# A change to a kernel

A Trainium2 kernel in Tile. Each change is traced through the code before it is run; then its result is given, and at the end why.

## The inputs

From the reference program:

~~~python
D_MODEL = 1024
BATCH = 1
SEQ = 2048
DEPTH = 1
N_HEADS = 16
N_KV_HEADS = 4
HEAD_DIM = 64
ATTN_WIDTH = N_HEADS * HEAD_DIM
KV_WIDTH = N_KV_HEADS * HEAD_DIM
WINDOW = 128
BLOCK = 128
REL_BUCKETS = 32
REL_MAX_DIST = 128
NEG_INF = -1e30
HYENA_WIDTH = 1024
HYENA_ORDER = 2
SHORT_CONV = 3
FILTER_EMB = 33
FILTER_HIDDEN = 64
DECAY_FAST = 0.3
DECAY_SLOW = 1.5
DECAY_TARGET = 1e-2
N_BRANCHES = 2
SPLIT_SIZES = (ATTN_WIDTH, KV_WIDTH, KV_WIDTH, ATTN_WIDTH,
               (HYENA_ORDER + 1) * HYENA_WIDTH, HYENA_WIDTH, N_BRANCHES * D_MODEL)
IN_COLS = ATTN_WIDTH + 2 * KV_WIDTH + ATTN_WIDTH + (HYENA_ORDER + 1) * HYENA_WIDTH + HYENA_WIDTH + N_BRANCHES * D_MODEL
DEEPNORM_ALPHA = (2 * DEPTH) ** 0.25
DEEPNORM_BETA = (8 * DEPTH) ** -0.25
LN_EPS = 1e-5
kernel_name = "hybrid_swa_hyena_deepnorm_encoder"
_drawn_inputs = setup_inputs
def setup_inputs(seed: int = 0) -> dict:
    key = jax.random.key(seed)
    ks = jax.random.split(key, 24)
    f32 = jnp.float32
    nrm = lambda k, shape, sc: jax.random.normal(k, shape, f32) * sc
    L_ = DEPTH
    C3 = (HYENA_ORDER + 1) * HYENA_WIDTH
    return {
        "x": nrm(ks[0], (BATCH, SEQ, D_MODEL), 1.0),
        "w_in": nrm(ks[1], (L_, D_MODEL, IN_COLS), D_MODEL ** -0.5),
        "rel_bias": nrm(ks[2], (REL_BUCKETS, N_HEADS), 0.5),
        "attn_sink": nrm(ks[3], (L_, N_HEADS), 0.5),
        "conv_w": nrm(ks[4], (L_, SHORT_CONV, C3), SHORT_CONV ** -0.5),
        "conv_b": nrm(ks[5], (L_, C3), 0.01),
        "filt_w1": nrm(ks[6], (L_, FILTER_EMB, FILTER_HIDDEN), FILTER_EMB ** -0.5),
        "filt_b1": nrm(ks[7], (L_, FILTER_HIDDEN), 0.1),
        "filt_w2": nrm(ks[8], (L_, FILTER_HIDDEN, FILTER_HIDDEN), FILTER_HIDDEN ** -0.5),
        "filt_b2": nrm(ks[9], (L_, FILTER_HIDDEN), 0.1),
        "filt_w3": nrm(ks[10], (L_, FILTER_HIDDEN, FILTER_HIDDEN), FILTER_HIDDEN ** -0.5),
        "filt_b3": nrm(ks[11], (L_, FILTER_HIDDEN), 0.1),
        "filt_w4": nrm(ks[12], (L_, FILTER_HIDDEN, 2 * HYENA_WIDTH), 0.05 * FILTER_HIDDEN ** -0.5),
        "filt_freq": 1.0 + nrm(ks[13], (L_, FILTER_HIDDEN), 0.05),
        "hyena_skip": nrm(ks[14], (L_, HYENA_WIDTH), 1.0),
        "w_branch_attn": nrm(ks[15], (L_, ATTN_WIDTH, D_MODEL), DEEPNORM_BETA * ATTN_WIDTH ** -0.5),
        "w_branch_hyena": nrm(ks[16], (L_, HYENA_WIDTH, D_MODEL), DEEPNORM_BETA * HYENA_WIDTH ** -0.5),
        "w_out": nrm(ks[17], (L_, D_MODEL, D_MODEL), DEEPNORM_BETA * D_MODEL ** -0.5),
        "ln_g": 1.0 + nrm(ks[18], (L_, D_MODEL), 0.01),
        "ln_b": nrm(ks[19], (L_, D_MODEL), 0.01),
    }
def setup_inputs(seed=0):
    import zlib
    import numpy as np
    out = dict(_drawn_inputs(seed))
    spreads = {}
    factors = {'rel_bias': 8.0,
     'attn_sink': 8.0,
     'conv_b': 31.504,
     'filt_b1': 8.0,
     'filt_b2': 7.515,
     'filt_b3': 7.564,
     'filt_freq': 8.0,
     'w_branch_attn': 4.906,
     'ln_g': 33.704,
     'ln_b': 32.981}
    for name, (base, spread) in spreads.items():
        noise = np.random.default_rng([zlib.crc32(name.encode()), seed]).standard_normal(out[name].shape)
        drawn = base * np.exp(spread * noise) if base else spread * noise
        out[name] = __import__('jax').numpy.asarray(drawn.astype(out[name].dtype))
    for name, factor in factors.items():
        out[name] = (out[name] * factor).astype(out[name].dtype)
    return out
~~~

## The kernel

This version passes the check below. Parts that the changes do not touch are left out, as marked.

~~~python
import math
from contextlib import ExitStack
import concourse.bass as bass
import concourse.tile as tile
from concourse import mybir
from concourse._compat import with_exitstack
F32 = mybir.dt.float32
F32R = mybir.dt.float32r
AF = mybir.ActivationFunctionType
ALU = mybir.AluOpType
AX = mybir.AxisListType
P = 128
S = 2048
D = 1024
NH = 16
NKV = 4
HD = 64
KT = 8
NCH = 4
CH = 512
NBLK = 16
T_Q, T_K, T_V, T_AG, T_HY, T_HG, T_BR = 0, 8, 10, 12, 20, 44, 52
FILL_N, FILL_A, FILL_GAP, FILL_B, AY = 4, 0.55, 0.09, 0.3, 6
W_RING = 5
PRE = 2
BR_AT = (range(6, 16, 2), range(0, 16, 2))
PARTS = ((0.5, 0.5, 1.0), (0.5, 0.5, 1.0))
BIGN = ("A11", "A12", "S2", "S1")
XOPS = ("A11", "A12", "S2", "S1", "S3", "A22", "S4")
XOP = dict(M1="A11", M2="A12", M3="S4", M4="A22", M5="S1", M6="S2", M7="S3")
WOP = dict(M1="B11", M2="B21", M3="B22", M4="T4", M5="T1", M6="T2", M7="T3")
TDEF = dict(T1=("B12", "B11"), T2=("B22", "T1"), T3=("B22", "B12"), T4=("B21", "T2"))
ACC = dict(M1=("Y", True), M2=("X", True), M3=("Z", False), M4=("Y", False), M5=("Z", True),
           M6=("Y", False), M7=("Y", False))
ALPHA = 2.0 ** 0.25
LN_EPS = 1e-5
MAGIC = 12582912.0
# ... lines 38 to 41 left out
def hybrid_layer_kernel(ctx: ExitStack, tc: tile.TileContext, a: dict, out: bass.AP):
    nc = tc.nc
    mm = nc.tensor.matmul
    def mmo(*args, **kw):
        tc.keep_in_program_order(nc.tensor.matmul(*args, **kw))
    def split(hi, lo, src, eng=None):
        nc.scalar.copy(out=hi, in_=src)
        return (eng or nc.vector).tensor_tensor(out=lo, in0=src, in1=hi.bitcast(F32), op=ALU.subtract)
    def raw_dma(o, i):
        nc.sync.dma_start(out=o.bitcast(F32), in_=i.bitcast(F32))
    dram = ctx.enter_context(tc.tile_pool(name="dram", bufs=1, space=bass.MemoryType.DRAM))
    const = ctx.enter_context(tc.tile_pool(name="const", bufs=1))
    ps = ctx.enter_context(tc.tile_pool(name="ps", bufs=1, space=bass.MemoryType.PSUM, reuse_waits="tile"))
# ... lines 55 to 57 left out
    def bank(k):
        if k in rota:
            turn[k] += 1
            k = rota[k][turn[k] % len(rota[k])]
        return ps.tile([P, CH], F32, name="ps_" + k, bufs=banks[k])
    zth_d = dram.tile([S, D], F32R, name="zth_d")
    ztl_d = dram.tile([S, D], F32R, name="ztl_d")
    xg_d = dram.tile([KT, P, S], F32R, name="xg_d")
    ag_d = dram.tile([KT, P, S], F32, name="ag_d")
    br_d = dram.tile([16, P, S], F32, name="br_d")
    ya_d = dram.tile([KT, P, S], F32R, name="ya_d")
    at_d = dram.tile([KT, P, S], F32, name="at_d")
    kk_d = dram.tile([NKV, P, S], F32R, name="kk_d")
    vv_d = dram.tile([NKV, P, NBLK, P], F32R, name="vv_d")
    zk_d = dram.tile([P, 32, 2, 2, CH], F32R, name="zk_d")
    gc_d = [dram.tile([P, 32, CH], F32R, name=f"gc_d{g}") for g in range(2)]
    s2_d = dram.tile([P, 32, 4, P], F32R, name="s2_d")
    ib_d = dram.tile([P, 2, 2, P], F32R, name="ib_d")
    yc_d = dram.tile([S, D], F32, name="yc_d")
    vec_d = dram.tile([NH, 512], F32, name="vec_d")
    rep_d = dram.tile([NH, P, 512], F32, name="rep_d")
    q_d = dram.tile([KT, P, S], F32R, name="q_d")
    xi_d = {n: dram.tile([P, 4, CH], F32R, name="xi_" + n) for n in XOPS}
    wi_d = {n: dram.tile([P, KT, D], F32R, name="i_" + n) for n in ("w_branch_attn", "w_out", "w_branch_hyena")}
    h_d = dram.tile([P, 64, 32], F32, name="h_d")
    ident = const.tile([P, P], F32, name="ident")
    sink = const.tile([P, NH], F32, name="sink")
    def transpose(o, i):
        return nc.tensor.transpose(out=o, in_=i, identity=ident)
    def transpose_o(o, i):
        tc.keep_in_program_order(transpose(o, i))
    def pool(name):
        return tc.tile_pool(name=name, bufs=1, reuse_waits="tile")
# ... lines 91 to 93 left out
    big = ctx.enter_context(tc.tile_pool(name="big", bufs=1, side="right", reuse_waits="tile"))
    def big_tiles(n):
        return tuple(big.tile([P, 4, CH], F32R, name=f"x{n}{p}") for p in "hl")
    def load_big(key, engs):
        wh, wl = [], []
        for i, n in enumerate(BIGN):
            h, l = big_tiles(n)
            raw_dma(l, wi_d[key][:, 2 * i:2 * i + 2].rearrange("p a (b c) -> p (a b) c", b=2))
            for k in range(4):
                split(h[:, k], l[:, k], l[:, k].bitcast(F32), engs[k % 2])
            for t, w in ((h, wh), (l, wl)):
                v = t.rearrange("p (a b) c -> p a (b c)", a=2)
                w += [v[:, 0], v[:, 1]]
        return wh, wl
    with p1:
        xpool = fx.enter_context(tc.tile_pool(name="xpool", bufs=1, side="right", reuse_waits="tile"))
        wpool = px.enter_context(tc.tile_pool(name="wpool", bufs=1, side="right", reuse_waits="tile"))
        edge = const.tile([P, 24, 2], F32, name="edge")
        gedge = const.tile([P, KT], F32, name="gedge")
        zedge = const.tile([P, KT], F32, name="zedge")
        cw = const.tile([P, 24, 4], F32, name="cw")
        def consts():
            nc.sync.dma_start(out=cw, in_=a["conv"])
            nc.sync.dma_start(out=ident, in_=a["ident"])
            nc.sync.dma_start(out=sink, in_=a["attn_sink"].partition_broadcast(P))
        xops, xparts = {}, {}
        def x_half():
            return xpool.tile([P, 2, CH], F32R, name="xq", bufs=12)
        def alloc_x():
            for n in XOPS:
                parts = [big_tiles(n)] if n in BIGN else [(x_half(), x_half()) for _ in range(2)]
                xparts[n] = parts
                xops[n] = [[t[i][:, k] for t in parts for k in range(4 // len(parts))] for i in range(2)]
        def w_raw():
            return wpool.tile([P, KT, P], F32, name="w_raw", bufs=3)
        def w_tmp():
            return wpool.tile([P, 4, P], F32, name="w_tmp", bufs=3)
        def load_x(p, c, k, dst):
            nc.sync.dma_start(out=dst, in_=a["xT"][:, 2 * p + c, k::4])
        def sums_x(k, r0, r1, tmp, engs):
            def op(i0, i1, f=ALU.subtract):
                o = tmp()
                nc.vector.tensor_tensor(out=o, in0=i0, in1=i1, op=f)
                return o
# ... lines 138 to 146 left out
        def split_x(n, k, e, src):
            h, l = xops[n]
            split(h[k], l[k], src, e)
        def sums_next(k):
            def tmp():
                return hyp[0].tile([P, CH], F32, name="xs", bufs=7)
            def op(o, i0, i1, f=ALU.subtract):
                nc.vector.tensor_tensor(out=o, in0=i0, in1=i1, op=f)
                return o
            def put(n, t):
                nc.sync.dma_start(out=xi_d[n][:, k].bitcast(F32), in_=t)
# ... lines 158 to 170 left out
        class Unit:
            def __init__(self, t0, t1, dst, done):
                self.t, self.dst, self.done = (t0, t1), dst, done
                self.raw, self.ops, self.tmp = None, {}, {}
            def load(self):
                if self.raw is None:
                    self.raw = [w_raw() for _ in range(2)]
                    for r, t in zip(self.raw, self.t):
                        nc.sync.dma_start(out=r, in_=a["w_in"][t])
            def src(self, n):
                if n[0] == "B":
                    return self.raw[int(n[2]) - 1][:, 4 * int(n[1]) - 4:4 * int(n[1])]
                if n not in self.tmp:
                    i0, i1 = (self.src(x) for x in TDEF[n])
                    self.tmp[n] = w_tmp()
                    w_sum[0].tensor_tensor(out=self.tmp[n], in0=i0, in1=i1, op=ALU.subtract)
                return self.tmp[n]
            def prep(self, m):
                self.load()
                v = self.src(WOP[m])
                h = wpool.tile([P, 4, P], F32R, name="w_h", bufs=W_RING)
                l = wpool.tile([P, 4, P], F32R, name="w_l", bufs=W_RING)
                last_split[:] = [split(h, l, v, nc.gpsimd)]
                self.ops[m] = h, l
# ... lines 195 to 237 left out
        def finish(u, m, o):
            def keep(n):
                u.tmp[n] = wpool.tile([P, CH], F32, name=n)
                nc.scalar.copy(out=u.tmp[n], in_=o)
            def add(ti, c, src, n):
                d = u.dst(ti, c)
                nc.vector.tensor_tensor(out=d, in0=src, in1=u.tmp.pop(n), op=ALU.add)
                u.done(ti, c, d)
# ... lines 246 to 260 left out
        def run(gen):
            for _ in gen:
                pass
        def write_z(tp, q, j):
            zh = hyp[0].tile([P, 4, P], F32R, name="zh", bufs=2)
            zl = hyp[0].tile([P, 4, P], F32R, name="zl", bufs=2)
            split(zh, zl, tp.rearrange("p (i c) -> p i c", i=4))
            for t_, d_ in ((zh, zth_d), (zl, ztl_d)):
                raw_dma(d_[q * CH:(q + 1) * CH, j * P:(j + 1) * P].rearrange("(i p) c -> p i c", p=P), t_)
# ... lines 270 to 272 left out
        def load_s1z(pl):
            s1z = pl.tile([P, 2, P], F32R, name="s1z")
            nc.gpsimd.dma_start(out=s1z, in_=a["c_s1z"])
            return s1z
        def z_pairs(fl, s1z, g, p0):
            gs = slice(g * CH, (g + 1) * CH)
            zt = fl.tile([P, 2, CH], F32R, name="zt", bufs=2)
# ... lines 280 to 283 left out
            for i in range(2):
# ... lines 285 to 287 left out
                zo = fl.tile([P, CH], F32, name="zo", bufs=2)
# ... lines 289 to 292 left out
        def hy_stage(p):
            base = 1024 * p
            with pool(f"hy{p}") as hy:
                hyp[0] = hy
                def raw(i):
                    t = hy.tile([P, 1026], F32, name="u", bufs=2) if i < 2 else \
                        hy.tile([P, 1025], F32, name="cv", bufs=3)
                    return t[:, 0:1024].rearrange("p (a c) -> p a c", a=2)
                def new_u(t):
                    u = hy.tile([P, 1026], F32, name="u", bufs=2)
                    if p == 0:
                        nc.gpsimd.memset(u[:, 0:2], 0.0)
                    else:
                        nc.gpsimd.tensor_copy(out=u[:, 0:2], in_=edge[:, t])
                    return u
                def conv(t, u):
                    y = hy.tile([P, 1025], F32, name="cv", bufs=3)
# ... lines 310 to 320 left out
                def z_unit(j):
                    ts, us, ys, cnt = (8 + j, 16 + j), {}, {}, [0, 0]
                    def dst(ti, c):
                        if ti not in us:
                            us[ti] = new_u(ts[ti])
                        return us[ti][:, 2 + c * CH:2 + c * CH + CH]
                    def done(ti, c, d):
# ... lines 328 to 343 left out
                        if p == 1 and j % 4 == 3:
                            tp = bank("b")
                            transpose(tp[0:4, 0:P], zedge[:, j - 3:j + 1])
                            zh = hy.tile([P, 4, P], F32R, name="zh", bufs=2)[0:4, 0]
                            zl = hy.tile([P, 4, P], F32R, name="zl", bufs=2)[0:4, 0]
# ... lines 349 to 364 left out
                def g_unit(j):
                    us, gs, x0, cnt = {}, {}, {}, [0, 0]
                    def dst(ti, c):
                        if ti == 0:
                            if 0 not in us:
                                us[0] = new_u(j)
                            return us[0][:, 2 + c * CH:2 + c * CH + CH]
                        gs[c] = hy.tile([P, CH], F32, name="gate", bufs=2)
                        return gs[c]
# ... lines 374 to 397 left out
                if p == 0:
# ... lines 399 to 413 left out
                    for k in range(4):
                        sums_x(k, r0[k], r1[k],
                               lambda: hy.tile([P, CH], F32, name="xs", bufs=7),
# ... lines 417 to 427 left out
        def ev_dst(pl):
            def dst(ti, c):
                return pl.tile([P, CH], F32, name="ev", bufs=2)
            return dst
        def store_unit(pl, t, d_, i, p, func=None):
            def done(ti, c, d):
                if func is not None:
                    nc.scalar.activation(out=d, in_=d, func=func)
                cc = 2 * p + c
                nc.sync.dma_start(out=d_[i + ti, :, cc * CH:(cc + 1) * CH].bitcast(F32), in_=d)
            return Unit(t, t + 1, ev_dst(pl), done)
        def k_unit(pl, p):
            def done(t, c, d):
                cc = 2 * p + c
                for h in range(2):
                    hr = slice(h * 64, h * 64 + 64)
                    ks = pl.tile([P, CH], F32R, name="ks", bufs=2)
                    nc.scalar.mul(out=ks[0:64], in_=d[hr], mul=0.125)
                    nc.vector.scalar_tensor_tensor(out=ks[64:128], in0=d[hr], scalar=0.125,
                                                   in1=ks[0:64].bitcast(F32), op0=ALU.mult, op1=ALU.subtract)
                    raw_dma(kk_d[2 * t + h, :, cc * CH:(cc + 1) * CH], ks)
            return Unit(T_K, T_K + 1, ev_dst(pl), done)
        def v_unit(pl, p):
            def done(t, c, d):
                cc = 2 * p + c
                tp = bank("c")
                for i in range(4):
                    transpose(tp[:, i * P:(i + 1) * P], d[:, i * P:(i + 1) * P])
                vs = pl.tile([P, 2, 4, 2, HD], F32R, name="vs")
                tpv = tp.rearrange("p (i h d) -> p h i d", i=4, h=2)
                for h in range(2):
                    split(vs[:, h, :, 0], vs[:, h, :, 1], tpv[:, h])
                    raw_dma(vv_d[2 * t + h, :, 4 * cc:4 * cc + 4], vs[:, h].rearrange("p i a d -> p i (a d)"))
            return Unit(T_V, T_V + 1, ev_dst(pl), done)
        def ag_units(pl, p, ts=range(0, KT, 2)):
            return [store_unit(pl, T_AG + t, ag_d, t, p, AF.Silu) for t in ts]
        def q_units(pl, p, ts=range(0, KT, 2)):
            return [store_unit(pl, T_Q + t, q_d, t, p) for t in ts]
        def br_units(pl, p, ts=range(0, 16, 2)):
            return [store_unit(pl, T_BR + t, br_d, t, p) for t in ts]
        def filter_mlp(fl):
            Hv = h_d.rearrange("p a b -> p (a b)")
            fv = fl.tile([P, 4], F32, name="fv")
            nc.sync.dma_start(out=fv, in_=a["filt_vec"])
            w1 = fl.tile([66, P], F32, name="w1")
            w2 = fl.tile([P, P], F32, name="w2")
            w3 = fl.tile([P, P], F32, name="w3")
# ... lines 475 to 477 left out
            for c in range(NCH):
                ft = fl.tile([66, CH], F32, name="ft", bufs=2)
                nc.sync.dma_start(out=ft, in_=a["feat"][:, c * CH:(c + 1) * CH])
                cur = ft
                for l, w in enumerate((w1, w2, w3)):
                    o = bank("a")
                    mm(o, w, cur, start=True, stop=True)
                    y = fl.tile([P, CH], F32, name="sy", bufs=2)
                    k = fl.tile([P, CH], F32, name="sk", bufs=2)
# ... lines 487 to 496 left out
                    if l < 2:
                        cur = fl.tile([P, CH], F32, name="sh", bufs=2)
                    else:
                        cur = fl.tile([P, CH], F32, name="H", bufs=2)
                    nc.scalar.activation(out=cur, in_=y, func=AF.Sin)
                nc.sync.dma_start(out=Hv[:, c * CH:(c + 1) * CH], in_=cur)
            rb = fl.tile([32, NH], F32, name="rb")
            nc.sync.dma_start(out=rb, in_=a["rel_bias"])
            oh = fl.tile([32, 512], F32, name="ft", bufs=2)
            nc.sync.dma_start(out=oh, in_=a["onehot"])
            mk = fl.tile([NH, 512], F32, name="sy", bufs=2)
# ... lines 508 to 510 left out
            vec = fl.tile([NH, 512], F32, name="sk", bufs=2)
# ... lines 512 to 515 left out
        def filter_setup(fl, wr):
            dl = fl.tile([P, D], F32, name="dl")
            nc.sync.dma_start(out=dl, in_=a["absdelta"].partition_broadcast(P))
            tn = fl.tile([P, 32], F32, name="tn")
            nc.sync.dma_start(out=tn, in_=a["tneg"])
            w4h = fl.tile([P, D], F32R, name="w4h")
            w4l = fl.tile([P, D], F32R, name="w4l")
            for g in range(2):
                gs = slice(g * CH, (g + 1) * CH)
                w4r = wr.tile([P, CH], F32, name="sy", bufs=2)
                nc.sync.dma_start(out=w4r, in_=a["filt_w4"][:, gs])
                split(w4h[:, gs], w4l[:, gs], w4r)
            s1k = fl.tile([P, 2, P], F32R, name="s1k")
            nc.gpsimd.dma_start(out=s1k, in_=a["c_s1k"])
            return dl, tn, w4h, w4l, s1k
        def filter_quads(fl, cs):
            dl, tn, w4h, w4l, s1k = cs
            def filt_quad(q):
                hs = fl.tile([P, 8, 64], F32, name="hs", bufs=2)
# ... lines 535 to 539 left out
                hh = fl.tile([P, 8, 64], F32R, name="hh")
                hl = fl.tile([P, 8, 64], F32R, name="hl")
                split(hh, hl, hs, nc.gpsimd)
                for i in range(4):
# ... lines 544 to 546 left out
                    for g in range(2):
# ... lines 548 to 552 left out
                        dc = fl.tile([P, CH], F32, name="dc", bufs=3)
                        nc.scalar.activation(out=dc, in_=dl[:, gs], func=AF.Exp, scale=tn[:, pr:pr + 1])
                        nc.vector.tensor_tensor(out=dc, in0=o, in1=dc, op=ALU.mult)
                        if pr == 0:
                            sk = fl.tile([P, CH], F32, name="ko", bufs=3)
                            nc.sync.dma_start(out=sk[0:1], in_=a["hyena_skip"][:, gs])
                            nc.vector.tensor_tensor(out=dc[0:1], in0=dc[0:1], in1=sk[0:1], op=ALU.add)
                        th = fl.tile([P, CH], F32R, name="th", bufs=3)
                        tl = fl.tile([P, CH], F32R, name="tl", bufs=3)
# ... lines 562 to 566 left out
                        ko = fl.tile([P, CH], F32, name="ko", bufs=3)
# ... lines 568 to 571 left out
        def attention(p, at, last=None):
            groups = (((0, 2), (3, 4), (5, 6)), ((7, 9), (10, 12), (13, 15)))[p]
            kvt = {}
            def load_kv(kv):
                kt, vt = [], {}
                for g, (b0, b1) in enumerate(groups):
                    k0, k1 = max(b0 - 1, 0), min(b1 + 1, NBLK - 1)
                    k_ = at.tile([P, (k1 - k0 + 1) * P], F32R, name=f"k{g}")
# ... lines 580 to 583 left out
                    v_ = at.tile([P, v1 - v0 + 1, P], F32R, name=f"v{g}")
# ... lines 585 to 593 left out
            def take(n):
                n = int(n) - taken[0]
                for _ in range(max(n, 0)):
                    next(fill, None)
                    taken[0] += 1
# ... lines 599 to 601 left out
            def setup(i):
# ... lines 603 to 606 left out
                W = (b1 - b0 + 1) * P
                tok = slice(b0 * P, b0 * P + W)
                if g == 0:
                    if qt % 2 == 0:
                        load_kv(qt // 2)
                    for h in range(2):
                        bias[2 * qt + h] = at.tile([P, 384], F32, name="bias", bufs=3)
                        nc.sync.dma_start(out=bias[2 * qt + h], in_=skew(rep_d, 2 * qt + h))
                qh = at.tile([P, 2, 384], F32R, name="qh", bufs=2)
                ql = at.tile([P, 2, 384], F32R, name="ql", bufs=2)
# ... lines 617 to 622 left out
                ag = at.tile([P, 384], F32, name="ag")
# ... lines 624 to 626 left out
            NS = len(steps)
            stages = [None] * NS
            def st_qk(s):
# ... lines 630 to 633 left out
                if n == c["b0"]:
                    c["ya"] = u["ya"] = at.tile([P, 384], F32, name="ya")
# ... lines 636 to 639 left out
                W = nk * P
# ... lines 641 to 651 left out
                for h in range(2):
                    sc = scs[h]
                    pb = at.tile([P, 386], F32, name="pb", bufs=4)
                    rm = at.tile([P, 4], F32, name="rm", bufs=6)
# ... lines 656 to 675 left out
            def st_tr(s):
# ... lines 677 to 679 left out
                for s0 in range(0, nk, 2):
# ... lines 681 to 687 left out
                    ph = at.tile([P, CH if s0 == 0 else 256], F32R, name=f"ph{s0}")
                    pl = at.tile([P, CH if s0 == 0 else 256], F32R, name=f"pl{s0}")
# ... lines 690 to 694 left out
            def st_pv(s):
# ... lines 696 to 711 left out
                tmp = at.tile([64, CH], F32, name="tmp")
# ... lines 713 to 720 left out
                if n == b1:
                    W = u["W"]
# ... lines 723 to 730 left out
                def part(x):
                    take(f0 + (total - f0) * min((s + PARTS[p][x]) / NS, 1.0))
# ... lines 733 to 782 left out
        with pool("kz1") as kz:
            g = stream(ag_units(kz, 1), mm)
            s1z = load_s1z(kz)
            for i in range(16):
                z_pairs(kz, s1z, 1, 2 * i)
                for _ in range(21):
                    next(g, None)
            run(g)
        def load_split(pl, src, engs):
            l = pl.tile([P, 2, CH], F32R, name="fl", bufs=4)
            h = pl.tile([P, 2, CH], F32R, name="fh", bufs=4)
            last_ld[:] = [nc.sync.dma_start(out=l.bitcast(F32), in_=src.bitcast(F32))]
            nc.scalar.copy(out=h, in_=l.bitcast(F32))
            for i, e in enumerate(engs):
                e.tensor_tensor(out=l[:, i], in0=l[:, i].bitcast(F32), in1=h[:, i].bitcast(F32),
                                op=ALU.subtract)
            return h, l
        mats = {}
        last_ld = []
        def mat_in(f):
            mats[f] = fa.tile([P, 4, P], F32R, name="mat", bufs=5)
            raw_dma(mats[f], s2_d[:, f])
        def fwd_in(n):
            f, g = divmod(n, 2)
            h, l = x_half(), x_half()
            last_ld[:] = [nc.sync.dma_start(out=l.bitcast(F32), in_=zk_d[:, f, g].bitcast(F32))]
            nc.scalar.copy(out=h, in_=l.bitcast(F32))
            for i, e in enumerate((nc.gpsimd if f % 2 else nc.vector, nc.gpsimd)):
                e.tensor_tensor(out=l[:, i], in0=l[:, i].bitcast(F32), in1=h[:, i].bitcast(F32), op=ALU.subtract)
            ins[n] = h, l
        def fwd(n, hl):
            f = n // 2
            h, l = hl
            m = mats[f]
            kp, zp = bank("f"), bank("f")
            for i, o in ((1, kp), (0, zp)):
                mmo(o, m[:, 0], h[:, i], start=True, stop=False)
                mmo(o, m[:, 1], h[:, i], start=False, stop=False)
                mmo(o, m[:, 0], l[:, i], start=False, stop=True)
            k = fa.tile([P, CH], F32, name="ka", bufs=2)
            nc.scalar.copy(out=k, in_=kp)
            t1 = fa.tile([P, CH], F32, name="t1", bufs=3)
            t2 = fa.tile([P, CH], F32, name="t2", bufs=3)
            lo_, hi_ = slice(0, 64), slice(64, 128)
            nc.vector.tensor_tensor(out=t1[lo_], in0=zp[lo_], in1=k[lo_], op=ALU.mult)
            nc.vector.scalar_tensor_tensor(out=t2[lo_], in0=zp[hi_], scalar=-1.0, in1=k[hi_],
                                           op0=ALU.mult, op1=ALU.mult)
            nc.vector.tensor_tensor(out=t1[hi_], in0=zp[lo_], in1=k[hi_], op=ALU.mult)
            nc.vector.tensor_tensor(out=t2[hi_], in0=zp[hi_], in1=k[lo_], op=ALU.mult)
            nc.gpsimd.tensor_tensor(out=t1, in0=t1, in1=t2, op=ALU.add)
            yh = fa.tile([P, CH], F32R, name="yh", bufs=4)
            yl = fa.tile([P, CH], F32R, name="yl", bufs=4)
            split(yh, yl, t1)
            return yh, yl
        def inv_a(n, y):
            f, g = divmod(n, 2)
            yh, yl = y
            m = mats[f]
            o = bank("b")
            mmo(o, m[:, 2], yh, start=True, stop=False)
            mmo(o, m[:, 3], yh, start=False, stop=False)
            mmo(o, m[:, 2], yl, start=False, stop=True)
            go = ff.tile([P, CH], F32, name="go", bufs=4)
            nc.scalar.copy(out=go, in_=o)
            nc.sync.dma_start(out=gc_d[g][:, f].bitcast(F32), in_=go)
        fa = None
        ff = None
        wa = []
        ins, ys = {}, {}
        def enter_fft(i):
            nonlocal fa
            if i == 0:
                px.close()
                fa = fx.enter_context(tc.tile_pool(name="fa", bufs=1, side="right", reuse_waits="tile"))
                mat_in(0)
                for n in range(PRE):
                    fwd_in(n)
                wa[:] = load_big("w_branch_attn", (nc.vector, nc.gpsimd))
            else:
                ys[i - 1] = fwd(i - 1, ins.pop(i - 1))
                fft_next(i - 1)
        def fft_next(n):
            f = n // 2
            if n + PRE < 64:
                fwd_in(n + PRE)
            if n % 2 and f + 1 < 32:
                mat_in(f + 1)
        with pool("at1") as at:
            attention(1, at, enter_fft)
    with ExitStack() as p2:
        def load_hyena(pl):
            wh = pl.tile([P, KT, D], F32R, name="b0")
            wl = pl.tile([P, KT, D], F32R, name="b1")
            yield [wh[:, k] for k in range(KT)], [wl[:, k] for k in range(KT)]
            for k in range(KT):
                raw_dma(wl[:, k], wi_d["w_branch_hyena"][:, k])
                for n in range(2):
                    ns = slice(n * CH, (n + 1) * CH)
                    split(wh[:, k, ns], wl[:, k, ns], wl[:, k, ns].bitcast(F32))
                yield
        def branch(wh, wl, yh, yl, dt_, o):
            ds = slice(dt_ * P, (dt_ + 1) * P)
            for k in range(KT):
                mm(o, wh[k][:, ds], yh[:, k], start=k == 0, stop=False)
                mm(o, wh[k][:, ds], yl[:, k], start=False, stop=False)
                mm(o, wl[k][:, ds], yh[:, k], start=False, stop=k == KT - 1)
        with pool("ff") as ff_:
            ff = ff_
            yc_v = yc_d.rearrange("(n m) c -> m n c", m=64)
            def inv_in(fb, n):
                q, g = divmod(n, 2)
                return load_split(fb, gc_d[g][8 * q:8 * q + 8].rearrange("(h a) f c -> (a f) h c", h=2),
                                  (nc.vector, nc.gpsimd))
            def inv_b(fb, n, hl):
                q, g = divmod(n, 2)
                h, l = hl
                o = bank("a")
                for hf in range(2):
                    mmo(o, ib[:, hf, 0], h[:, hf], start=hf == 0, stop=False)
                    mmo(o, ib[:, hf, 1], h[:, hf], start=False, stop=False)
                    mmo(o, ib[:, hf, 0], l[:, hf], start=False, stop=hf == 1)
                go = ff.tile([P, CH], F32, name="go", bufs=4)
                nc.scalar.copy(out=go, in_=o)
                nc.sync.dma_start(out=yc_v[4 * q:4 * q + 4, :, g * CH:(g + 1) * CH], in_=go)
            def ay_in(c, k):
                yl = ff.tile([P, 2, 256], F32R, name="ayl", bufs=AY)
                yh = ff.tile([P, 2, 256], F32R, name="ayh", bufs=AY)
                nc.sync.dma_start(out=yl.bitcast(F32),
                                  in_=ya_d[k:k + 2, :, c * 256:c * 256 + 256].rearrange("k p c -> p k c").bitcast(F32))
                split(yh, yl, yl.bitcast(F32), nc.gpsimd)
                return yh, yl
            def attn_out():
                nxt = [ay_in(0, k) for k in range(0, KT, 2)]
                for c in range(8):
                    cs = slice(c * 256, c * 256 + 256)
                    ys, nxt = nxt, []
                    for d in range(0, KT, 2):
                        g = ff.tile([P, 2, 256], F32, name="ga", bufs=2)
                        os = [bank("mm")[:, 0:256] for _ in range(2)]
                        for kp in range(4):
                            for i, o in enumerate(os):
                                ds = slice((d + i) * P, (d + i + 1) * P)
                                for k in (2 * kp, 2 * kp + 1):
                                    yh, yl = (t[:, k % 2] for t in ys[kp])
                                    mmo(o, wah[k][:, ds], yh, start=k == 0, stop=False)
                                    mmo(o, wah[k][:, ds], yl, start=False, stop=False)
                                    mmo(o, wal[k][:, ds], yh, start=False, stop=k == KT - 1)
                                if kp == 3:
                                    nc.any.tensor_copy(out=g[:, i], in_=o)
                                    if i == 1:
                                        nc.sync.dma_start(out=at_d[d:d + 2, :, cs].rearrange("k p c -> p k c"), in_=g)
                                yield
                            if c < 7 and d == KT - 2:
                                nxt.append(ay_in(c + 1, 2 * kp))
            fill = attn_out()
            drained = [0]
            def drain(frac):
                while drained[0] < frac * 256:
                    next(fill, None)
                    drained[0] += 1
            wah, wal = wa
            ib = ff.tile([P, 2, 2, P], F32R, name="ib")
            raw_dma(ib, ib_d)
            LAG = 3
            for n in range(2, 64 + LAG):
                if n < 64:
                    ys[n] = fwd(n, ins.pop(n))
                    fft_next(n)
                    drain((n - FILL_N) * FILL_A / (63 - FILL_N))
                if n >= LAG:
                    inv_a(n - LAG, ys.pop(n - LAG))
                    drain((n - FILL_N + 0.5) * FILL_A / (63 - FILL_N))
            fx.close()
            bigh = ctx.enter_context(tc.tile_pool(name="bigh", bufs=1, side="right", reuse_waits="tile"))
            with pool("fb") as fb:
                ins = {n: inv_in(fb, n) for n in range(3)}
                drain(FILL_A + FILL_GAP)
                wb = load_hyena(bigh)
                wbh, wbl = next(wb)
                for n in range(32):
                    if n % 4 == 3:
                        with tc.issue_after(last_ld[0].ins):
                            next(wb, None)
                    inv_b(fb, n, ins.pop(n))
                    if n + 3 < 32:
                        ins[n + 3] = inv_in(fb, n + 3)
                    drain(FILL_A + FILL_GAP + n * FILL_B / 31)
            fo0 = ctx.enter_context(tc.tile_pool(name="fo0", bufs=1, side="right", reuse_waits="tile"))
            def prep(c, bk="c"):
                cs = slice(c * 256, c * 256 + 256)
                yh = fo0.tile([P, KT, 256], F32R, name="yh", bufs=2)
                yl = fo0.tile([P, KT, 256], F32R, name="yl", bufs=2)
                for n in range(2):
                    ks = slice(n * 4, n * 4 + 4)
                    yc = [fo0.tile([P, CH], F32, name="yc", bufs=3) for i in range(2)]
                    for i in range(2):
                        r0 = c * 256 + i * P
                        nc.sync.dma_start(out=yc[i], in_=yc_d[r0:r0 + P, n * CH:(n + 1) * CH])
                    last_ld[:] = [nc.sync.dma_start(out=yl[:, ks].bitcast(F32),
                                                    in_=xg_d[ks, :, cs].rearrange("k p c -> p k c").bitcast(F32))]
                    for kk in range(4):
                        k = n * 4 + kk
                        tp = bank(bk)[:, 0:256]
                        for i in range(2):
                            transpose(tp[:, i * P:(i + 1) * P], yc[i][:, kk * P:(kk + 1) * P])
                        y = fo0.tile([P, 256], F32, name="yp", bufs=2)
                        nc.vector.tensor_tensor(out=y, in0=tp, in1=yl[:, k].bitcast(F32), op=ALU.mult)
                        split(yh[:, k], yl[:, k], y)
                return yh, yl
            nxt = prep(0, "b")
            drain(1.0)
            with tc.issue_after(last_ld[0].ins):
                woh, wol = load_big("w_out", (nc.gpsimd, nc.vector))
        with pool("fo") as fo:
            lng = fo.tile([P, D], F32, name="lng")
            lnb = fo.tile([P, D], F32, name="lnb")
            nc.sync.dma_start(out=lng, in_=a["ln_g"].partition_broadcast(P))
            nc.sync.dma_start(out=lnb, in_=a["ln_b"].partition_broadcast(P))
            eps = fo.tile([P, 1], F32, name="eps")
            nc.vector.memset(eps, LN_EPS)
            br_v = br_d.rearrange("(t d) p s -> p d t s", t=2)
            for c in range(8):
                cs = slice(c * 256, c * 256 + 256)
                yh, yl = nxt
                if c < 7:
                    nxt = prep(c + 1)
                mh = fo.tile([P, KT, 256], F32R, name="mh")
                ml = fo.tile([P, KT, 256], F32R, name="ml")
                for d in range(KT):
                    o = bank("mm")[:, 0:256]
                    branch(wbh, wbl, yh, yl, d, o)
                    g = fo.tile([P, 2, 256], F32, name="ga", bufs=2)
                    nc.sync.dma_start(out=g, in_=br_v[:, d, :, cs])
                    ar = fo.tile([P, 256], F32, name="ar", bufs=2)
# ... lines 1017 to 1022 left out
                for i in range(2):
                    ts = slice(i * P, (i + 1) * P)
                    row = c * 256 + i * P
                    xr = fo.tile([P, D], F32, name="xr", bufs=2)
                    nc.sync.dma_start(out=xr, in_=a["x"][row:row + P])
                    st = fo.tile([P, 2, 6], F32, name="st", bufs=2)
                    mv = fo.tile([P, 2], F32, name="mv", bufs=2)
                    sd = fo.tile([P, 1], F32, name="sd", bufs=2)
# ... lines 1031 to 1048 left out
def skew(rep, h):
    v = rep[h]
    return bass.AP(tensor=v.tensor, offset=v.offset + 127, ap=[[511, P], [1, 384]])
def _round_r(v):
    import numpy as np
    b = np.ascontiguousarray(v, np.float32).view(np.uint32).astype(np.uint64)
    b = (b + 0x7FF + ((b >> 12) & 1)) & 0xFFFFF000
    return b.astype(np.uint32).view(np.float32)
def _pair(m):
    import numpy as np
    hi = _round_r(m.astype(np.float32))
    lo = _round_r((m - hi.astype(np.float64)).astype(np.float32))
    return hi, lo
def _t5_bucket(rel):
    import numpy as np
    half, max_exact = 16, 8
    ret = (rel > 0).astype(np.int32) * half
    n = np.abs(rel)
    n_safe = np.maximum(n, 1).astype(np.float32)
    large = max_exact + (np.log(n_safe / max_exact) / math.log(128 / max_exact)
                         * (half - max_exact)).astype(np.int32)
    large = np.minimum(large, half - 1)
    return (ret + np.where(n < max_exact, n, large)).astype(np.int32)
# ... lines 1072 to 1162 left out
    def bd(w):
        w = np.asarray(w)[0]
        o = np.zeros((2 * w.shape[0], P), w.dtype)
        o[:w.shape[0], :64] = w
        o[w.shape[0]:, 64:] = w
        return o
# ... lines 1169 to 1180 left out
def kernel(**inputs):
# ... lines 1182 to 1186 left out
    for name, v in arrays.items():
        feeds[f"in_{name}_dram"] = v
        aps[name] = nc.dram_tensor(f"in_{name}_dram", v.shape, mybir.dt.from_np(v.dtype),
                                   kind="ExternalInput").ap()
    out = nc.dram_tensor("out_0_dram", (S, D), F32, kind="ExternalOutput").ap()
# ... lines 1192 to 1196 left out
~~~

## The check

Each version is built for the chip and then run in the instruction-level simulator with its race detector on. The run must end, and the outputs must be finite and agree with the reference within bounds. A version can fail by a data race, a semaphore race, a deadlock, NaN or inf, wrong values, a read of memory that it has not written, or a refusal by the build. The simulator fills memory that was never written with NaN and refuses most reads of bytes that still belong to an earlier tile. Tile gives a tile its slot at its first write; tiles of one tag take their slots in the order in which the code first writes them, while other ready work may be reordered; a deadlock over slots is found when the kernel is built.

## Change 1, to the kernel above

~~~diff
--- before.py
+++ after.py
@@ -23,6 +23,7 @@
 FILL_N, FILL_A, FILL_GAP, FILL_B, AY = 4, 0.55, 0.09, 0.3, 6
 W_RING = 5
 PRE = 2
+FILL_0 = 0.05
 BR_AT = (range(6, 16, 2), range(0, 16, 2))
 PARTS = ((0.5, 0.5, 1.0), (0.5, 0.5, 1.0))
 BIGN = ("A11", "A12", "S2", "S1")
@@ -95,16 +96,19 @@
     def big_tiles(n):
         return tuple(big.tile([P, 4, CH], F32R, name=f"x{n}{p}") for p in "hl")
     def load_big(key, engs):
-        wh, wl = [], []
+        wh, wl, ts = [], [], []
         for i, n in enumerate(BIGN):
             h, l = big_tiles(n)
             raw_dma(l, wi_d[key][:, 2 * i:2 * i + 2].rearrange("p a (b c) -> p (a b) c", b=2))
-            for k in range(4):
-                split(h[:, k], l[:, k], l[:, k].bitcast(F32), engs[k % 2])
+            ts.append((h, l))
             for t, w in ((h, wh), (l, wl)):
                 v = t.rearrange("p (a b) c -> p a (b c)", a=2)
                 w += [v[:, 0], v[:, 1]]
-        return wh, wl
+        yield wh, wl
+        for h, l in ts:
+            for k in range(4):
+                split(h[:, k], l[:, k], l[:, k].bitcast(F32), engs[k % 2])
+            yield
     with p1:
         xpool = fx.enter_context(tc.tile_pool(name="xpool", bufs=1, side="right", reuse_waits="tile"))
         wpool = px.enter_context(tc.tile_pool(name="wpool", bufs=1, side="right", reuse_waits="tile"))
@@ -800,7 +804,7 @@
         mats = {}
         last_ld = []
         def mat_in(f):
-            mats[f] = fa.tile([P, 4, P], F32R, name="mat", bufs=5)
+            mats[f] = fa.tile([P, 4, P], F32R, name="mat", bufs=4)
             raw_dma(mats[f], s2_d[:, f])
         def fwd_in(n):
             f, g = divmod(n, 2)
@@ -854,19 +858,74 @@
             if i == 0:
                 px.close()
                 fa = fx.enter_context(tc.tile_pool(name="fa", bufs=1, side="right", reuse_waits="tile"))
-                mat_in(0)
+                t = x_half().rearrange("p a (b c) -> p (a b) c", c=P)
+                raw_dma(t, s2_d[:, 0:2].rearrange("p f m c -> p (f m) c"))
+                mats[0], mats[1] = t[:, 0:4], t[:, 4:8]
                 for n in range(PRE):
                     fwd_in(n)
-                wa[:] = load_big("w_branch_attn", (nc.vector, nc.gpsimd))
+                wa.append(load_big("w_branch_attn", (nc.vector, nc.gpsimd)))
+                wa.append(next(wa[0]))
+                ay_first()
             else:
                 ys[i - 1] = fwd(i - 1, ins.pop(i - 1))
                 fft_next(i - 1)
+                next(wa[0])
+                next(wa[0])
+                drain(i * FILL_0)
         def fft_next(n):
             f = n // 2
             if n + PRE < 64:
                 fwd_in(n + PRE)
-            if n % 2 and f + 1 < 32:
+            if n % 2 and 1 <= f < 31:
                 mat_in(f + 1)
+        def ay_in(c, k):
+            yl = ff.tile([P, 2, 256], F32R, name="ayl", bufs=AY)
+            yh = ff.tile([P, 2, 256], F32R, name="ayh", bufs=AY)
+            nc.sync.dma_start(out=yl.bitcast(F32),
+                              in_=ya_d[k:k + 2, :, c * 256:c * 256 + 256].rearrange("k p c -> p k c").bitcast(F32))
+            split(yh, yl, yl.bitcast(F32), nc.gpsimd)
+            return yh, yl
+        def ay_first():
+            for i in range(2):
+                h, l = (x_half().rearrange("p a (b c) -> p (a b) c", c=256) for _ in range(2))
+                raw_dma(l, ya_d[4 * i:4 * i + 4, :, 0:256].rearrange("k p c -> p k c"))
+                for j in range(2):
+                    js = slice(2 * j, 2 * j + 2)
+                    split(h[:, js], l[:, js], l[:, js].bitcast(F32), nc.gpsimd)
+                    ay.append((h[:, js], l[:, js]))
+        def attn_out():
+            wah, wal = wa[1]
+            nxt = ay
+            for c in range(8):
+                cs = slice(c * 256, c * 256 + 256)
+                ys, nxt = nxt, []
+                for d in range(0, KT, 2):
+                    g = None
+                    os = [bank("mm")[:, 0:256] for _ in range(2)]
+                    for kp in range(4):
+                        for i, o in enumerate(os):
+                            ds = slice((d + i) * P, (d + i + 1) * P)
+                            for k in (2 * kp, 2 * kp + 1):
+                                yh, yl = (t[:, k % 2] for t in ys[kp])
+                                mmo(o, wah[k][:, ds], yh, start=k == 0, stop=False)
+                                mmo(o, wah[k][:, ds], yl, start=False, stop=False)
+                                mmo(o, wal[k][:, ds], yh, start=False, stop=k == KT - 1)
+                            if kp == 3:
+                                if g is None:
+                                    g = (ff if c else fa).tile([P, 2, 256], F32, name="ga", bufs=2)
+                                nc.any.tensor_copy(out=g[:, i], in_=o)
+                                if i == 1:
+                                    nc.sync.dma_start(out=at_d[d:d + 2, :, cs].rearrange("k p c -> p k c"), in_=g)
+                            yield
+                        if c < 7 and d == KT - 2:
+                            nxt.append(ay_in(c + 1, 2 * kp))
+        ay = []
+        fill = attn_out()
+        drained = [0]
+        def drain(frac):
+            while drained[0] < frac * 256:
+                next(fill, None)
+                drained[0] += 1
         with pool("at1") as at:
             attention(1, at, enter_fft)
     with ExitStack() as p2:
@@ -904,43 +963,6 @@
                 go = ff.tile([P, CH], F32, name="go", bufs=4)
                 nc.scalar.copy(out=go, in_=o)
                 nc.sync.dma_start(out=yc_v[4 * q:4 * q + 4, :, g * CH:(g + 1) * CH], in_=go)
-            def ay_in(c, k):
-                yl = ff.tile([P, 2, 256], F32R, name="ayl", bufs=AY)
-                yh = ff.tile([P, 2, 256], F32R, name="ayh", bufs=AY)
-                nc.sync.dma_start(out=yl.bitcast(F32),
-                                  in_=ya_d[k:k + 2, :, c * 256:c * 256 + 256].rearrange("k p c -> p k c").bitcast(F32))
-                split(yh, yl, yl.bitcast(F32), nc.gpsimd)
-                return yh, yl
-            def attn_out():
-                nxt = [ay_in(0, k) for k in range(0, KT, 2)]
-                for c in range(8):
-                    cs = slice(c * 256, c * 256 + 256)
-                    ys, nxt = nxt, []
-                    for d in range(0, KT, 2):
-                        g = ff.tile([P, 2, 256], F32, name="ga", bufs=2)
-                        os = [bank("mm")[:, 0:256] for _ in range(2)]
-                        for kp in range(4):
-                            for i, o in enumerate(os):
-                                ds = slice((d + i) * P, (d + i + 1) * P)
-                                for k in (2 * kp, 2 * kp + 1):
-                                    yh, yl = (t[:, k % 2] for t in ys[kp])
-                                    mmo(o, wah[k][:, ds], yh, start=k == 0, stop=False)
-                                    mmo(o, wah[k][:, ds], yl, start=False, stop=False)
-                                    mmo(o, wal[k][:, ds], yh, start=False, stop=k == KT - 1)
-                                if kp == 3:
-                                    nc.any.tensor_copy(out=g[:, i], in_=o)
-                                    if i == 1:
-                                        nc.sync.dma_start(out=at_d[d:d + 2, :, cs].rearrange("k p c -> p k c"), in_=g)
-                                yield
-                            if c < 7 and d == KT - 2:
-                                nxt.append(ay_in(c + 1, 2 * kp))
-            fill = attn_out()
-            drained = [0]
-            def drain(frac):
-                while drained[0] < frac * 256:
-                    next(fill, None)
-                    drained[0] += 1
-            wah, wal = wa
             ib = ff.tile([P, 2, 2, P], F32R, name="ib")
             raw_dma(ib, ib_d)
             LAG = 3
@@ -948,10 +970,10 @@
                 if n < 64:
                     ys[n] = fwd(n, ins.pop(n))
                     fft_next(n)
-                    drain((n - FILL_N) * FILL_A / (63 - FILL_N))
+                    drain(2 * FILL_0 + (n - FILL_N) * (FILL_A - 2 * FILL_0) / (63 - FILL_N))
                 if n >= LAG:
                     inv_a(n - LAG, ys.pop(n - LAG))
-                    drain((n - FILL_N + 0.5) * FILL_A / (63 - FILL_N))
+                    drain(2 * FILL_0 + (n - FILL_N + 0.5) * (FILL_A - 2 * FILL_0) / (63 - FILL_N))
             fx.close()
             bigh = ctx.enter_context(tc.tile_pool(name="bigh", bufs=1, side="right", reuse_waits="tile"))
             with pool("fb") as fb:
@@ -992,7 +1014,10 @@
             nxt = prep(0, "b")
             drain(1.0)
             with tc.issue_after(last_ld[0].ins):
-                woh, wol = load_big("w_out", (nc.gpsimd, nc.vector))
+                wo = load_big("w_out", (nc.gpsimd, nc.vector))
+                woh, wol = next(wo)
+                for _ in wo:
+                    pass
         with pool("fo") as fo:
             lng = fo.tile([P, D], F32, name="lng")
             lnb = fo.tile([P, D], F32, name="lnb")
~~~

### Trace

1. The diff, hunk by hunk.
 - Constant `FILL_0 = 0.05` is added.
 - `load_big` becomes a generator. It yields `wh, wl` after four DMAs into the `l` tiles. Then each `next` does the four `split`s of one tile pair (tags `x{n}h`, `x{n}l`, one buffer each).
 - Tag `mat` goes from 5 to 4 buffers.
 - `enter_fft(0)`: mats 0 and 1 share one `xq` tile. `wa` holds the generator and the operand lists. `ay_first()` takes four `xq` tiles.
 - `enter_fft(i>0)`: adds two `next(wa[0])` and `drain(i * FILL_0)`.
 - `fft_next`: `mat_in` only for `1 <= f < 31`.
 - `ay_in`, `attn_out`, `fill` and `drain` move ahead of `attention(1, ...)`. `g` is taken late, from `fa` for c=0 and from `ff` afterwards.
 - The drain fractions in the FFT loop are rebased on `2 * FILL_0`.
 - The `w_out` load runs its generator to the end at once.

2. Shapes of the shared mat tile. `x_half()` is [128,2,512] F32R. `"p a (b c) -> p (a b) c"` with c=128 gives [128,8,128]. `s2_d[:, 0:2]` is [128,2,4,128] and flattens to the same shape. `mats[0]` is planes 0-3 and `mats[1]` planes 4-7, and `m[:, 0]` to `m[:, 3]` index them as before. The shapes close.

3. Are all mats loaded once? mats 0 and 1 come at entry. `fft_next(1)` has f=0, so nothing is loaded. `fft_next(3)` has f=1 and loads mat 2, ahead of `fwd(4)`. `fft_next(61)` has f=30 and loads mat 31. `fft_next(63)` has f=31 and loads nothing. The set is complete.

4. Are 4 `mat` buffers enough? mat f is last read by `inv_a(2f+1)` in trip n=2f+4. At trip n=2f+1, where mat f+1 is written, f-1, f and f+1 are live: three. mat f-2 was last read in trip 2f. Closed.

5. `xq` has 12 buffers. At entry 1 (mats) + 4 (`fwd_in(0)`, `fwd_in(1)`) + 4 (`ay_first`) = 9. `fwd_in(2)` makes 11, and `fwd_in(3)` needs a 12th and a 13th. The first pair is last read by `fwd(0)`, traced before that, so two slots can come back and the live total is 11. The mats tile itself lives until `inv_a(3)` in trip 6. If slots come from a free set, as Tile's scheduler does, `fwd_in(3)` takes a slot freed by `fwd(0)` and no cycle forms. A strict rotation would have `fwd_in(3)` wait on `inv_a(3)`, behind `fwd(3)`. The free set closes this.

6. How often does `enter_fft` run? The lines of `attention` that call `last` are left out. The printed loop starts at `n = 2` with `ys[n] = fwd(n, ins.pop(n))`, and later `inv_a(0)` and `inv_a(1)` pop `ys`, so i=1 and i=2 must both have run, and a call with i=3 would pop `ins[2]` before the loop does. The calls are i = 0, 1, 2.

7. Does the generator run out? At i=0 `next(wa[0])` reaches `yield wh, wl`. Four tile pairs give four more yields. i=1 takes two and i=2 takes two, total four. No StopIteration.

8. What is split at each call? The lists are filled by `w += [v[:, 0], v[:, 1]]`, so pair A11 holds k=0,1; A12 holds k=2,3; S2 holds k=4,5; S1 holds k=6,7. At i=1 the two `next` calls split A11 and A12, so `wah[0..3]` are written and `wal[0..3]` are residues. S2's and S1's `h` tiles have no writer yet; their `l` tiles hold the raw weights from `raw_dma`.

9. How far does `drain(1 * FILL_0)` go? 0.05 * 256 = 12.8, so `drained` runs 0 to 13: thirteen steps of `attn_out`. With c=0, d=0, the order is kp outer, i inner, a yield after each i:
 - step 1: kp=0, i=0, k=0,1; step 2: kp=0, i=1.
 - steps 3, 4: kp=1, k=2,3.
 - step 5: kp=2, i=0, k=4,5: `mmo(o, wah[k][:, ds], yh, start=k == 0, stop=False)` with k=4.
 - steps 7, 8: k=6,7. Steps 9 to 13: d=2, up to kp=2, i=0, again k=4,5.
 Step 5 reads `wah[4]`, the first half of the new `xS2h` tile. Its only writer is `nc.scalar.copy(out=hi, in_=src)` inside `split`, reached by the first `next(wa[0])` of `enter_fft(2)`. Could an earlier write count? The earlier `xS2h` tile held x operands under the same tag, but `big_tiles(n)` makes a new tile, and those bytes are another tile's data. Could the scheduler move the split forward? Dependencies follow traced order: the later write becomes a write-after-read behind the matmul, not its producer. So nothing supplies the value. This is a failure on every schedule.

10. The companion fault: `wal[4]` at step 5 is written, but only by `raw_dma(l, ...)`, so it is the full weight instead of the residue. Even with a readable `h`, the sum for d=0 would be wrong. This comes with the same matmul group, after the unwritten `wah[4]` operand.

11. Operands of `ay_first`. Each `xq` tile viewed with c=256 is [128,4,256]; two tile pairs give four (yh, yl) pairs, k = 0..7 in twos. `ys[kp]` with `t[:, k % 2]` matches. `split(..., nc.gpsimd)` uses SBUF only. The columns 0:256 of `ya_d` are blocks 0 and 1; the store is in an omitted line, but `groups` covers blocks 0-6 in the first attention pass.

12. Is `ff` touched while None? By i=2, `drain(0.1)` reaches 26 steps (25.6 rounded up). Step 25 opens d=6; step 26 is kp=0, i=1 and stops at its yield, before `nxt.append(ay_in(...))`. `g` for d=0, 2, 4 comes from `fa`. The first `ff` access is at step 27, inside the `ff` pool. Closed.

13. `fa` lifetime: c=0 ends at step 32. In the loop, n=6 already asks for 0.1 + 2*0.45/59 = 0.115, or 30 steps, and 0.55 (141 steps) is reached by n=63, before `fx.close()`. Closed. The bank map behind `bank("mm")` beside attention is left out, so that place stays open.

14. `w_out`: `next(wo)` and then the for loop complete all splits before `pool("fo")`. Closed.

15. Weighing. The certain fault, met first, is step 9: the thirteen steps drained at i=1 cross k=4..7 while only k=0..3 have been split, so a TensorE matmul takes a stationary operand from a tile nothing has written. The raw `wal` values are second. A builder that turns the unwritten tile's missing slot into a cycle would show a deadlock instead, which is less likely. The forecast is a read of unwritten memory.

Verdict before the run: it reads memory that it has not written, or goes out of bounds (chance of passing: 4 in 100).

### Result

The version read memory that it had not written, or went out of bounds.

~~~text
RuntimeError: Attempt to read data for sbuf tensor xS2h_19654 (id: 3812) accessed memory that's potentially conflicting with
  - xS2h_10052 (line 97, id: 1995)
~~~

## Trying a fix

Step 9 found it: `xS2h_19654` is the new tile behind `wah[4]` and `wah[5]`, read by drained step 5 with no traced writer, so its bytes still belong to `xS2h_10052`. Step 10's raw `wal[4]` is the companion. All four split groups must precede the first drain.

~~~diff
--- before.py
+++ after.py
@@ -870,6 +870,6 @@
                 ys[i - 1] = fwd(i - 1, ins.pop(i - 1))
                 fft_next(i - 1)
-                next(wa[0])
-                next(wa[0])
+                for _ in wa[0]:
+                    pass
                 drain(i * FILL_0)
         def fft_next(n):
~~~

The loop runs all four split groups at i=1, before the thirteen drained steps, and finds an exhausted generator at i=2. Every `wah` and `wal` plane is then final before its first matmul. No tile or buffer is added; `xq` stays at 11 live of 12. The splits now bunch between attention stages, though still later than in the passing kernel. The main risk is a wrong value or bank clash that the first fault hid. Chance of passing: 88 in 100.

The patched version passed the check.

The run confirms the cure in the simulator (not run on a chip). The patch gives up splitting two pairs per call: all four groups now run at i=1. The cause's "must precede the first drain" is too strong: stopping that drain after four steps would also do. The forecast's "11 live of 12" is false: once `fwd(0)` and `fwd(1)` are traced, 13 `xq` tiles less 4 leaves 9.

## Why change 1 failed

A read needs its writer earlier in traced order, and the check refuses most reads of bytes that still belong to an earlier tile. Before the change `load_big` split every pair before it returned, and `fill` was created only after that.

A chip would be harmed too (not run): by the code, the matmul would have no split weight to multiply.

The trace in hindsight. The forecast of the failure was right, and step 9 decided it.

Step 5 is false where it says "the live total is 11". `fwd_in(3)` is traced after both `fwd(0)` and `fwd(1)`, so 13 tiles less 4 leaves 9. Its conclusion does not depend on this.

Step 6 inferred the calls i = 0, 1, 2 from the later loop, since the calling lines are left out. Step 11 leaned on the omitted `ya_d` store, and step 13 left the bank map open. The patched version passed, which settles these as far as the simulator goes. The raw `wal[4]` of step 10 is absent there, since the same loop also finishes the residues.

To carry over. When a load is turned into a generator that hands out its operands before filling them, count how many consumer steps run between its yields, and check every index they read against the pieces already written.
